# A change to a kernel

A Trainium2 kernel in raw Bass. Each change is traced through the code before it is run; then its result is given, and at the end why.

## The inputs

From the reference program:

~~~python
D_MODEL = 1024
BATCH = 1
SEQ = 1024
DEPTH = 1
DEC_BATCH = 8
DEC_SEQ = 1
PAST_LEN = 2048
PAGE_SIZE = 128
N_HEADS = 8
KV_HEADS = 2
HEADS_PER_GROUP = N_HEADS // KV_HEADS
HEAD_DIM = 64
Q_DIM = N_HEADS * HEAD_DIM
KV_DIM = KV_HEADS * HEAD_DIM
CMP_LEN = 32
CMP_STRIDE = 16
CMP_HID = 2 * HEAD_DIM
SEL_LEN = 64
N_SEL_BLOCKS = 16
WINDOW = 512
Q_BLOCK = 128
GM_GROUPS = 4
GM_CHUNK = 128
GM_DIM = D_MODEL // 2
GM_GROUP_DIM = GM_DIM // GM_GROUPS
D_FF = -(-8 * D_MODEL // (3 * 256)) * 256
PLE_DIM = 256
N_BUCKETS = 32
MAX_DISTANCE = 128
EPS = 1e-6
NEG_INF = -1e30
FORCE_SCORE = 1e6
IN_DIM = Q_DIM + 6 * KV_DIM + 3 * N_HEADS + 2 * GM_DIM + 2 * D_MODEL
kernel_name = 'nsa_gmlp_parallel_hybrid_step'
~~~

The reference program's inputs, by name, type and shape:

~~~text
x_prompt: float32 [1, 1024, 1024]
x_sample: float32 [8, 1, 1024]
cache_cmp_kv: float32 [1, 160, 128, 2, 2, 64]
cache_slc_kv: float32 [1, 160, 128, 2, 2, 64]
state_win_kv: float32 [1, 8, 512, 2, 2, 64]
page_table: int32 [8, 16]
p_prompt: float32 [1, 1, 1024, 256]
p_sample: float32 [1, 8, 1, 256]
rel_bias: float32 [32, 8]
ln_mix_pre: float32 [1, 1024]
w_in: float32 [1, 1024, 4376]
cmp_pe_k: float32 [1, 32, 64]
cmp_w1_k: float32 [1, 2048, 128]
cmp_w2_k: float32 [1, 128, 64]
cmp_pe_v: float32 [1, 32, 64]
cmp_w1_v: float32 [1, 2048, 128]
cmp_w2_v: float32 [1, 128, 64]
gm_ln_g: float32 [1, 512]
gm_ln_b: float32 [1, 512]
gm_ws: float32 [1, 4, 128, 128]
gm_bs: float32 [1, 4, 128]
w_branch_nsa: float32 [1, 512, 1024]
w_branch_gm: float32 [1, 512, 1024]
w_out: float32 [1, 1024, 1024]
ln_mix_post: float32 [1, 1024]
ln_ffn_pre: float32 [1, 1024]
w_ffn_gate: float32 [1, 1024, 2816]
w_ffn_up: float32 [1, 1024, 2816]
w_ffn_down: float32 [1, 2816, 1024]
ln_ffn_post: float32 [1, 1024]
w_ple: float32 [1, 256, 1024]
w_ple_gate: float32 [1, 1024, 1024]
ln_ple_post: float32 [1, 1024]
~~~

## The kernel

This version passes the check below. Parts that the changes do not touch are left out, as marked.

~~~python
import itertools
from contextlib import ExitStack
import concourse.bass as bass
from concourse import mybir
F32 = mybir.dt.float32
F32R = mybir.dt.float32r
I32 = mybir.dt.int32
ALU = mybir.AluOpType
ACT = mybir.ActivationFunctionType
AX = mybir.AxisListType.X
P = 128
D = 1024
T = 1024
B = 8
N = T + B
NT = 3
NW = N // NT
DC = D // P
TT = T // P
# ... lines 20 to 26 left out
NSEL = 33
# ... lines 28 to 42 left out
class Stage:
# ... lines 44 to 48 left out
    def sems(self, names):
        new = [self.k.nc.alloc_semaphore(f"{self.name}_{n}") for n in names.split()]
        self.mine += new
        return new
    def psum(self, what, shape):
        return self.stack.enter_context(self.k.nc.psum_tensor(f"{self.name}_{what}", shape, F32))
# ... lines 55 to 59 left out
def build(nc, g, out, scratch, kept):
    with ExitStack() as ctx:
# ... lines 62 to 66 left out
        sizes = {"X": DC * N, "H": DC * N, "Z": 21360, "W": 2048, "CW": 4096}
# ... lines 68 to 74 left out
        k.X = place("X", "X", [P, DC, N])
        k.HL = place("HL", "X", [P, DC, N], F32R)
        k.Hr = place("Hr", "H", [P, DC * N])
        k.HH = place("HH", "H", [P, DC, N], F32R)
# ... lines 79 to 81 left out
        k.XL = place("XL", "Z", [P, DC, N], F32R)
# ... lines 83 to 85 left out
        k.E = sb("E", [P, 5632])
        k.R1 = sb("R1", [P, N])
        k.ident = sb("ident", [P, P])
        k.ones = sb("ones", [P, P])
        k.gains = sb("gains", [P, 5, DC])
# ... lines 91 to 97 left out
        k.KH = place("KH", "W", [P, 2, 2, T], F32R)
        k.KL = place("KL", "W", [P, 2, T], F32R, 4096)
# ... lines 100 to 115 left out
        k.F = chunks(k.Z[:, 2 * FP * N:(2 * FP + 8) * N], 8)
        k.sq = chunks(k.E[:, 2 * N:4 * N], 2)
        k.ssq = k.E[:, 4 * N:5 * N]
        k.wfull = [ctx.enter_context(nc.semaphore(f"weights_full_{i}")) for i in range(2)]
        k.wcount = [0, 0]
        k.vtok = k.E[:, 0:9 * GM].rearrange("p (t f) -> p t f", f=GM)
        k.KC = k.E[:, 0:9 * P].rearrange("p (b n) -> p b n", b=9)
        k.VC = k.E[:, 9 * P:18 * P].rearrange("p (b n) -> p b n", b=9)
        k.QS8 = k.Hr[:, 8192:8256].rearrange("p (b h) -> p b h", b=B)
        k.OC = k.E[:, 5176:5240].rearrange("p (b h) -> p b h", b=B)
        k.BB = k.ON[:, 0:2, 0:704]
        k.S = samples(k.ONr[:, 2 * N:2 * N + 704])
        k.unit = k.ONr[:, 704:832]
        k.GT = k.ONr[:, 832:960]
        k.cmp_past = [k.ONr[:, 0:4096], k.Hr[:, 0:4096]]
        k.w1 = k.CW[:].rearrange("p (kv c m) -> p kv c m", kv=2, c=16)
        k.cmp_gathered = [ctx.enter_context(nc.semaphore(f"cmp_gathered_{i}")) for i in range(2)]
        k.w1_in = ctx.enter_context(nc.semaphore("w1_in"))
        k.kv_stored = ctx.enter_context(nc.semaphore("kv_stored"))
        xr = k.X[:].rearrange("p c t -> p (c t)")
        k.past = [x[:, 4096 * i:4096 * (i + 1)] for x in (xr, k.Hr) for i in range(2)]
        k.gathered = [ctx.enter_context(nc.semaphore(f"gathered_{i}")) for i in range(4)]
        k.NB = k.E[:, 2304:4352].rearrange("p (h j) -> p h j", h=H)
        k.BC = k.E[:, 4352:5304].rearrange("p (h m) -> p h m", h=H)
        k.WM = k.E[:, 5304:5432]
        k.used = []
        load_x(k)
        project(k)
        compress(k)
        forget_semaphores(k)
        select_blocks(k)
        sample_attention(k)
        bias_tables(k)
        prompt_attention(k)
        forget_semaphores(k)
# ... lines 151 to 159 stand in the diff
    with Stage(k, "load") as st:
        xtok = k.Z[:, 0:9 * D].rearrange("p (t f) -> p t f", f=D)
        ps = st.psum("ps", [P, 4, 1024])
        x_in = st.sems(" ".join(f"x_in_{t}" for t in range(9)))
        eye_in, const_in, ones_set, transposed, copied_even, copied_odd, rel_in, rel_sub, pid_in, pid_mul, squared = st.sems(
            "eye_in const_in ones_set transposed copied_even copied_odd rel_in rel_sub pid_in pid_mul squared")
        SQ = [k.Hr[:, D * t:D * (t + 1)] for t in range(TT)] + [k.E[:, 0:D]]
        w = g["w_in"]
        pid1 = st.stack.enter_context(nc.sbuf_tensor("pid1", [P, B + 1], I32))
        far = st.stack.enter_context(nc.sbuf_tensor("far", [32, H], F32))
        copied = (copied_even, copied_odd)
        block = st.block()
        @block.sync
        def _(sp):
            sp.dma_start(k.ident[:], g["eye"]).then_inc(eye_in, 16)
            for t in range(TT):
                sp.dma_start(xtok[:, t, :], g["x_prompt"][t * P:(t + 1) * P, :]).then_inc(x_in[t], 16)
                if t == 5:
                    sp.dma_start(xtok[0:B, TT, :], g["x_sample"]).then_inc(x_in[TT], 16)
                    sp.dma_start(k.W[:, 0, :, :], weight(w, KV0)).then_inc(k.wfull[0], 16)
            sp.dma_start(k.W[:, 1, :, :], weight(w, KV0 + P)).then_inc(k.wfull[1], 16)
            for i, n in enumerate(("ln_mix_pre", "ln_mix_post", "ln_ffn_pre", "ln_ffn_post", "ln_ple_post")):
                sp.dma_start(k.gains[:, i, :], g[n].rearrange("a (c p) -> p (a c)", p=P),
                             allow_slow_non_contiguous=True).then_inc(const_in, 16)
            sp.wait_ge(const_in, 5 * 16)
        @block.scalar
        def _(act):
# ... lines 187 to 194 left out
            for t in (0, 1, 2, 3, 4, 5, 8, 6, 7):
                m = P if t < TT else B
                act.wait_ge(x_in[t], 16)
                nc.scalar.activation(SQ[t][0:m], xtok[0:m, t, :], ACT.Square, accum_out=k.tiny[0:m, t:t + 1]).then_inc(squared, 1)
                if t % 2:
                    act.wait_ge(transposed, t + 1)
                    nc.scalar.activation(k.XA[:, :, t * P:(t + 1) * P], ps[:, t % 4].rearrange("p (c t) -> p c t", c=DC),
                                         ACT.Copy).then_inc(copied_odd, 1)
            act.wait_ge(copied_odd, 4)
            act.wait_ge(squared, 9)
        @block.gpsimd
        def _(pool):
            pool.wait_ge(pid_in, 17 * 16)
            nc.gpsimd.tensor_scalar(pid1[:, 0:B], pid1[:, 0:B], 8, None, ALU.mult).then_inc(pid_mul, 1)
            pool.wait_ge(pid_mul, 1)
            nc.gpsimd.tensor_tensor(k.pid[:], pid1[:, 0:B], pid1[:, B:B + 1].to_broadcast([P, B]),
                                    ALU.add).then_inc(pid_mul, 1)
            pool.wait_ge(pid_mul, 2)
        @block.tensor
        def _(pe):
            pe.wait_ge(eye_in, 16)
            for t in range(9):
                m = P if t < TT else B
                pe.wait_ge(x_in[t], 16)
                if t >= 4:
                    pe.wait_ge(copied[t % 2], t // 2 - 1)
                for c in range(DC):
                    last = nc.tensor.transpose(ps[:, t % 4, c * P:c * P + m], xtok[0:m, t, c * P:(c + 1) * P],
                                               k.ident[0:m, 0:m])
                last.then_inc(transposed, 1)
        @block.vector
        def _(dve):
# ... lines 227 to 229 left out
            for t in range(0, 9, 2):
                m = P if t < TT else B
                dve.wait_ge(transposed, t + 1)
                nc.vector.tensor_copy(k.XA[:, :, t * P:t * P + m],
                                      ps[:, t % 4].rearrange("p (c t) -> p c t", c=DC)[:, :, 0:m]).then_inc(copied_even, 1)
            dve.wait_ge(rel_in, 32)
            nc.vector.tensor_tensor(k.relb[0:32, :], k.relb[0:32, :], far[:], ALU.subtract).then_inc(rel_sub, 1)
            dve.wait_ge(rel_sub, 1)
            dve.wait_ge(ones_set, 3)
            dve.wait_ge(copied_even, 5)
# ... lines 240 to 243 left out
class SquareSum:
    def __init__(self, k, st):
        self.k = k
        self.go, self.squared, self.summed = st.sems("ssq_go ssq_squared ssq_summed")
    def start(self, dve):
        dve.sem_inc(self.summed, 1)
        dve.wait_ge(self.summed, 1)
        self.k.nc.vector.memset(self.k.ssq, 0.0).then_inc(self.summed, 1)
    def square(self, act, chunk, m, s):
        act.wait_ge(self.summed, m + 1)
        act.sem_inc(self.go, 1)
        self.k.nc.scalar.activation(tokens(self.k.sq[:, s, :]), chunk, ACT.Square).then_inc(self.squared, 1)
    def add(self, dve, m, s):
        k = self.k
        dve.wait_ge(self.squared, m + 1)
        dve.wait_ge(self.summed, m + 2)
        k.nc.vector.tensor_tensor(k.ssq, k.ssq, k.sq[:, s, :], ALU.add).then_inc(self.summed, 1)
def norm_stage(k, name, src, residual=None, onto=None, spill=False, known=False):
    nc = k.nc
    with Stage(k, name) as st:
        ps = st.psum("ps", [P, NT, 512])
        squared, summed, mean, inverse, root, scaled, added_pool, added, spilled = st.sems(
            "squared summed mean inverse root scaled added_pool added spilled")
        sq, ssq = k.sq, k.ssq
        rstd = k.E[:, 0:N]
        ring = chunks(k.E[:, N:5 * N], 4)
# ... lines 270 to 274 left out
        def _(sp):
            if spill:
                sp.dma_start(k.kept, k.X[:].rearrange("p c t -> p (c t)")).then_inc(spilled, 16)
                sp.wait_ge(spilled, 16)
        @block.scalar
        def _(act):
            for c in range(0 if known else DC):
                if c >= 2:
                    act.wait_ge(summed, c - 1)
                nc.scalar.activation(sq[:, c % 2, :], src[:, c, :], ACT.Square).then_inc(squared, 1)
            act.wait_ge(inverse, 2)
            nc.scalar.activation(rstd, rstd, ACT.Sqrt).then_inc(root, 1)
        @block.tensor
        def _(pe):
            if not known:
                pe.wait_ge(summed, DC)
            for n in range(NT):
                last = nc.tensor.matmul(ps[:, n, 0:NW], k.ones[:], ssq[:, n * NW:(n + 1) * NW], start=True, stop=True)
            last.then_inc(mean, 1)
        @block.vector
        def _(dve):
            for c in range(0 if known else DC):
                dve.wait_ge(squared, c + 1)
                if c == 0:
                    nc.vector.tensor_copy(ssq, sq[:, 0, :]).then_inc(summed, 1)
                else:
                    dve.wait_ge(summed, c)
                    nc.vector.tensor_tensor(ssq, ssq, sq[:, c % 2, :], ALU.add).then_inc(summed, 1)
            dve.wait_ge(mean, 1)
            nc.vector.tensor_scalar(tokens(rstd), ps[:, :, 0:NW], EPS, None, ALU.add).then_inc(inverse, 1)
            dve.wait_ge(inverse, 1)
            nc.vector.reciprocal(rstd, rstd).then_inc(inverse, 1)
            dve.wait_ge(root, 1)
            if residual is None:
                return
            gain = k.gains[:, residual, :]
            def add(c):
                dve.wait_ge(scaled, c + 1)
                nc.vector.tensor_tensor(k.X[:, c, :], onto[:, c, :], ring[:, c % 4, :], ALU.add).then_inc(added, 1)
            for c in range(DC):
# ... lines 315 to 319 left out
                nc.vector.scalar_tensor_tensor(out=ring[:, c % 4, :], in0=src[:, c, :], scalar=gain[:, c:c + 1],
                                               in1=rstd, op0=ALU.mult, op1=ALU.mult).then_inc(scaled, 1)
                if c and c - 1 not in on_pool:
                    add(c - 1)
            add(DC - 1)
            dve.wait_ge(added, DC - len(on_pool))
        @block.gpsimd
        def _(pool):
            if residual is not None:
                for n, c in enumerate(on_pool):
                    pool.wait_ge(scaled, c + 1)
                    nc.gpsimd.tensor_tensor(k.X[:, c, :], onto[:, c, :], ring[:, c % 4, :], ALU.add).then_inc(added_pool, 1)
                pool.wait_ge(added_pool, len(on_pool))
class NormSplit:
    def __init__(self, k, st, gain, rstd):
        self.k, self.gain, self.rstd = k, gain, rstd
        self.scaled, self.hi_done, self.lo_done = st.sems("h_scaled h_hi h_lo")
        self.ring = chunks(k.E[:, 2 * N:5 * N], 3)
    def vector(self, dve):
        k, nc = self.k, self.k.nc
        def scale(c):
            if c >= 3:
                dve.wait_ge(self.lo_done, c - 2)
            nc.vector.scalar_tensor_tensor(out=self.ring[:, c % 3, :], in0=k.X[:, c, :], scalar=k.gains[:, self.gain, c:c + 1],
                                           in1=self.rstd, op0=ALU.mult, op1=ALU.mult).then_inc(self.scaled, 1)
        scale(0)
        scale(1)
        for c in range(DC):
            dve.wait_ge(self.hi_done, c + 1)
            nc.vector.tensor_tensor(k.HL[:, c, :], self.ring[:, c % 3, :], k.HH[:, c, :].bitcast(F32),
                                    ALU.subtract).then_inc(self.lo_done, 1)
            if c + 2 < DC:
                scale(c + 2)
    def scalar(self, act):
        for c in range(DC):
            act.wait_ge(self.scaled, c + 1)
            self.k.nc.scalar.activation(self.k.HH[:, c, :], self.ring[:, c % 3, :], ACT.Copy).then_inc(self.hi_done, 1)
class GainSplit:
    def __init__(self, k, st, gain, src):
        self.k, self.gain, self.src = k, gain, src
        self.hi_done, self.lo_done = st.sems("h_hi h_lo")
    def scalar(self, act, c):
        k = self.k
        k.nc.scalar.activation(k.HH[:, c, :], self.src[:, c, :], ACT.Copy, scale=k.gains[:, self.gain, c:c + 1]).then_inc(self.hi_done, 1)
    def vector(self, dve, c):
        k = self.k
        dve.wait_ge(self.hi_done, c + 1)
        k.nc.vector.scalar_tensor_tensor(out=k.HL[:, c, :], in0=self.src[:, c, :], scalar=k.gains[:, self.gain, c:c + 1],
                                         in1=k.HH[:, c, :].bitcast(F32), op0=ALU.mult, op1=ALU.subtract).then_inc(self.lo_done, 1)
def weight(ap, at, cols=P):
    return ap[:, bass.ds(at, cols)].rearrange("(c p) m -> p c m", p=P)
def row_sums(k, ps, sq, first=True, last=True):
    for t in range(9):
        m = P if t < TT else B
        x = k.nc.tensor.matmul(ps[0:m, t:t + 1], sq[:, t * P:t * P + m], k.ones[:, 0:1], start=first, stop=last)
    return x
def row_spread(k, flat, rs):
    for t in range(9):
        m = P if t < TT else B
        x = k.nc.tensor.matmul(flat[:, t * P:t * P + m], rs[0:m, t:t + 1].to_broadcast([m, P]), k.ident[0:m, 0:m], start=True, stop=True)
    return x
class RowRoot:
    def __init__(self, k, st, name):
        self.k = k
        self.rs = k.tiny[:, 0:9]
        self.cleared, self.mean, self.inverse, self.rooted = st.sems(" ".join(f"{name}_{x}" for x in ("cleared", "mean", "inverse", "rooted")))
    def clear(self, dve):
        self.k.nc.vector.memset(self.rs[:, TT:TT + 1], 1.0).then_inc(self.cleared, 1)
    def vector(self, dve, ps):
        nc = self.k.nc
        dve.wait_ge(self.cleared, 1)
        dve.wait_ge(self.mean, 1)
        nc.vector.tensor_scalar(self.rs[:, 0:TT], ps[:, 0:TT], EPS, None, ALU.add).then_inc(self.inverse, 1)
        nc.vector.tensor_scalar(self.rs[0:B, TT:TT + 1], ps[0:B, TT:TT + 1], EPS, None, ALU.add).then_inc(self.inverse, 1)
        dve.wait_ge(self.inverse, 2)
        nc.vector.reciprocal(self.rs, self.rs).then_inc(self.inverse, 1)
    def scalar(self, act):
        act.wait_ge(self.inverse, 3)
        self.k.nc.scalar.activation(self.rs, self.rs, ACT.Sqrt).then_inc(self.rooted, 1)
# ... lines 399 to 404 left out
def split_tile(k, acc, s, ws, hi, lo, nk, first=0, more=False, wait=None):
# ... lines 406 to 408 left out
        for part, src in ((0, hi), (0, lo), (1, hi)):
# ... lines 410 to 413 left out
def split_weights(k, pool, s, ws, nk, hi_done, count, split_done):
    w = k.W[:, s, 0:nk, :]
    k.nc.gpsimd.tensor_copy(k.WS[:, ws, 0, 0:nk, :], w).then_inc(hi_done, 1)
    pool.wait_ge(hi_done, count + 1)
    k.nc.gpsimd.tensor_tensor(k.WS[:, ws, 1, 0:nk, :], w, k.WS[:, ws, 0, 0:nk, :].bitcast(F32),
                              ALU.subtract).then_inc(split_done, 1)
def project(k):
    nc, g, out, w = k.nc, k.g, k.out, k.g["w_in"]
    NG = 4
    with Stage(k, "proj") as st:
        acc = st.psum("acc", [P, 2, NT, 512])
        tp = st.psum("tp", [P, 2, 512])
        mm_done, acc_free, acted, tr_done, tp_free, hi_done, split_done, split_half, inverse, rooted, spilled, samples_copied = st.sems(
            "mm_done acc_free acted tr_done tp_free hi_done split_done split_half inverse rooted spilled samples_copied")
        gm_in, w_turned, w_masked, stats, norm, v_ready, biased, gated, smp_t, smp, v_stored = st.sems(
            "gm_in w_turned w_masked stats norm v_ready biased gated smp_t smp v_stored")
        h = GainSplit(k, st, 0, k.XA)
        rs = k.tiny[:, 0:9]
# ... lines 432 to 449 left out
        turned = [x for x in users if x[0] in ("kv", "gate", "v")]
# ... lines 451 to 509 left out
        def _(pool):
            pool.wait_ge(k.wfull[0], base[0] + full[0])
            for b in range(2):
                c = slice(4 * b, 4 * b + 4)
                nc.gpsimd.tensor_copy(k.WS[:, 0, 0, c, :], k.W[:, 0, c, :]).then_inc(hi_done, 1)
                pool.wait_ge(hi_done, b + 1)
                nc.gpsimd.tensor_tensor(k.WS[:, 0, 1, c, :], k.W[:, 0, c, :], k.WS[:, 0, 0, c, :].bitcast(F32),
                                        ALU.subtract).then_inc(split_half if b == 0 else split_done, 1)
# ... lines 518 to 523 left out
            pool.wait_ge(gated, NG)
# ... lines 525 to 527 left out
        def _(pe):
            def turn(x):
# ... lines 530 to 535 left out
                for q in range(3):
# ... lines 537 to 544 left out
                    last.then_inc(tr_done, 1)
            def spread():
                pe.wait_ge(rooted, 1)
                for q in range(3):
# ... lines 549 to 557 left out
                    last.then_inc(tr_done, 1)
            for u, x in enumerate(users):
                kind, i = x
                if kind == "gm":
# ... lines 562 to 565 left out
                    flat = acc[:, u % 2].rearrange("p n w -> p (n w)")
# ... lines 567 to 579 left out
                if j == 0:
                    pe.wait_ge(split_half, 1)
                    split_tile(k, acc, 0, 0, k.HH, k.HL, 4, more=True, wait=(pe, h.lo_done))
# ... lines 583 to 597 left out
        def _(act):
            def copy(x):
                n = 3 + 3 * turned.index(x)
                kind, i = x
                for q in range(3):
                    act.wait_ge(tr_done, n + q + 1)
                    src = tp[:, (n + q) % 2, :]
# ... lines 605 to 647 left out
        def _(dve):
            def evacuate(u):
# ... lines 650 to 652 left out
                src, r = acc[:, u % 2, :, 0:NW], tokens(k.R1[:])
# ... lines 654 to 666 left out
            def mixed(u):
# ... lines 668 to 738 left out
def compress(k):
    nc, g = k.nc, k.g
    with Stage(k, "cmp") as st:
        tp = st.psum("tp", [P, 4, 512])
# ... lines 743 to 745 left out
        prompt_in, regrouped_k, regrouped_v, w_in, w2_cleared, w2_placed, pe_done, pe_copied, tr_done, tp_copied, pre_done, silu_done, kv_done, kv_copied, vc_cleared = st.sems(
            "prompt_in regrouped_k regrouped_v w_in w2_cleared w2_placed pe_done pe_copied tr_done tp_copied pre_done silu_done kv_done kv_copied vc_cleared")
        G = [x.rearrange("p (r f) -> p r f", r=16) for x in k.cmp_past]
# ... lines 749 to 885 left out
def select_blocks(k):
    nc, g = k.nc, k.g
    R = B * H
    with Stage(k, "sel") as st:
        ps = st.psum("ps", [P, 8, 512])
        cleared, q_placed, const_in, scored, negated, exped, inverted, scaled, turned, turned_out, imp1, imp1_out, imp, imp_out, placed, out_c, ranked, row, widened, mask_turned, mask_out, bias_out, tables, cleared_self, oc_out, lg, qf = st.sems(
# ... lines 892 to 903 left out
        S = room(128, R)[:, 0:NCS]
# ... lines 905 to 909 left out
        SC = room(36, R)[:, 0:NSEL]
        before = room(NSEL * NSEL, R)
# ... lines 912 to 916 left out
        spread = room(2 * P, 24).rearrange("p (r n) -> p r n", r=2)
# ... lines 918 to 967 left out
        def _(dve):
# ... lines 969 to 1015 left out
            one = SC.unsqueeze(1).to_broadcast([R, NSEL, NSEL])
# ... lines 1017 to 1049 left out
def sample_attention(k):
    nc, g = k.nc, k.g
    with Stage(k, "smp") as st:
        tp = st.psum("tp", [P, 4, 512])
# ... lines 1054 to 1057 left out
        tr_done, copied_even, copied_odd, scored, added, maxed, max_turned, max_out, diag, max_spread, centred, exped, summed, sum_spread, inverted, factor, p_ready, pv_done, o_cleared, o_copied, o_turned, o_done, turn_now = st.sems(
            "tr_done copied_even copied_odd scored added maxed max_turned max_out diag max_spread centred exped summed sum_spread "
            "inverted factor p_ready pv_done o_cleared o_copied o_turned o_done turn_now")
        copied = (copied_even, copied_odd)
        G = [x.rearrange("p (r f) -> p r f", r=16) for x in k.past]
        GW = k.CW[:].rearrange("p (j r f) -> p j r f", j=4, r=4)
# ... lines 1064 to 1067 left out
        M1, dg, L1, F = (k.ONr[:, o + 64 * i:o + 64 * (i + 1)] for i in range(4))
# ... lines 1069 to 1100 left out
        def _(pe):
            with pe.Fori(0, 2) as i:
                for u in range(20):
# ... lines 1104 to 1110 left out
                    for x in range(4):
                        src = G[j][:, 4 * q + x, 0:P] if q < 4 else GW[:, j, x, 0:P]
# ... lines 1113 to 1151 left out
        def _(dve):
# ... lines 1153 to 1155 left out
            with dve.Fori(0, 2) as i:
                def add(pair):
# ... lines 1158 to 1210 left out
        ps = st.psum("ps", [P, 4, 512])
# ... lines 1212 to 1286 left out
def prompt_attention(k):
    nc = k.nc
    S = 8 * TT
    with Stage(k, "att") as st:
        sS = st.psum("slc", [P, 1024])
        sW = st.psum("win", [P, 1024])
        tp = st.psum("tp", [P, 3, 512])
# ... lines 1294 to 1297 left out
        flat = [k.Hr[:, 3584:5376], k.Hr[:, 5376:7168]]
# ... lines 1299 to 1316 left out
        copied = {"act": act_copied, "dve": dve_copied}
# ... lines 1318 to 1323 left out
        def turned(s, j):
# ... lines 1325 to 1424 left out
        def _(act):
# ... lines 1426 to 1441 left out
            def copies(s, groups):
                for q in groups:
                    if copier[g0[s] + q][0] == "act":
# ... lines 1445 to 1447 left out
                        dst, src = evacuate(s, q)
# ... lines 1449 to 1478 left out
        def _(dve):
            def queries(i):
# ... lines 1481 to 1487 left out
                for gr in range(2):
                    own, other = slice(gr * HD, (gr + 1) * HD), slice((1 - gr) * HD, (2 - gr) * HD)
                    dve.wait_ge(q_hi, 2 * i + gr + 1)
                    nc.vector.scalar_tensor_tensor(out=QT[other, i % 2, :, gr, :], in0=q[own], scalar=-1.0,
                                                   in1=QT[own, i % 2, :, gr, :].bitcast(F32), op0=ALU.mult,
                                                   op1=ALU.subtract).then_inc(q_ready, 1)
# ... lines 1494 to 1550 left out
            def copies(s):
                for q in range(ng[s]):
                    if copier[g0[s] + q][0] == "dve":
# ... lines 1554 to 1556 left out
                        dst, src = evacuate(s, q)
                        nc.vector.tensor_copy(dst, src).then_inc(dve_copied, 1)
# ... lines 1559 to 1576 left out
def merge(k):
    nc, g, w = k.nc, k.g, k.g["w_in"]
    with Stage(k, "merge") as st:
        acc = st.psum("acc", [P, 2, NT, 512])
        mm = st.sems("gates_done branch_done")
        scaled, sig, gated, merged, slot_open, hi_done, split_done, slot_ok = st.sems(
# ... lines 1583 to 1592 left out
        def _(sp):
            with sp.Fori(0, 8) as m:
                for j in range(2):
# ... lines 1596 to 1599 left out
                    if j == 0:
                        for gr in range(2):
                            sp.dma_start(k.W[gr * HD:(gr + 1) * HD, 1, 0:4, :], nsa[gr][:, :, bass.ds(m * P, P)]).then_inc(k.wfull[1], 16)
# ... lines 1603 to 1607 left out
        def _(pe):
            pe.sem_inc(mm[0], 1)
            pe.sem_inc(mm[1], 1)
            with pe.Fori(0, 8) as m:
                for j in range(2):
                    pe.wait_ge(split_done, 2 * m + j + 2)
                    pe.wait_ge(scaled, 2 * m + j + 2)
                    split_tile(k, acc, 0, j, k.HH, k.HL, DC, wait=(pe, h.lo_done) if j == 0 else None).then_inc(mm[0], 1)
                    pe.wait_ge(k.wfull[1], 48 * m + base[1] + (32, 48)[j])
                    pe.wait_ge(gated, 2 * m + j + 2)
                    gemm_tile(k, acc, 1, (k.ON, k.OG)[j], 4).then_inc(mm[1], 1)
        @block.gpsimd
        def _(pool):
            pool.sem_inc(split_done, 1)
            with pool.Fori(0, 8) as m:
                for j in range(2):
                    pool.wait_ge(k.wfull[0], 32 * m + base[0] + 16 * j + 16)
                    pool.wait_ge(scaled, 2 * m + j + 1)
                    pool.sem_inc(slot_ok, 1)
                    split_weights(k, pool, 0, j, DC, hi_done, 2 * m + j, split_done)
            pool.wait_ge(k.wfull[0], base[0] + 8 * 32 + 16)
            pool.wait_ge(scaled, 2 + 15)
            split_weights(k, pool, 0, 0, DC, hi_done, 16, split_done)
        @block.scalar
        def _(act):
            for c in range(DC):
                h.scalar(act, c)
            with act.Fori(0, 8) as m:
                for j in range(2):
                    act.wait_ge(scaled, 2 * m + j + 3)
                    nc.scalar.activation(SA[:, j, :], SA[:, j, :], ACT.Sigmoid).then_inc(sig, 1)
        @block.vector
        def _(dve):
            dve.sem_inc(gated, 2)
            dve.sem_inc(scaled, 2)
# ... lines 1643 to 1645 left out
            with dve.Fori(0, 8) as m:
                dve.wait_ge(merged, m + 1)
                for j in range(2):
                    dve.wait_ge(mm[0], 2 * m + j + 2)
                    dve.wait_ge(gated, 2 * m + j + 1)
                    nc.vector.tensor_tensor(tokens(SA[:, j, :]), acc[:, 0, :, 0:NW], tokens(k.R1[:]), ALU.mult).then_inc(scaled, 1)
                    dve.wait_ge(sig, 2 * m + j + 1)
                    dve.wait_ge(mm[1], 2 * m + j + 2)
                    nc.vector.tensor_tensor(tokens(TM[:, j, :]), tokens(SA[:, j, :]), acc[:, 1, :, 0:NW], ALU.mult).then_inc(gated, 1)
                dve.wait_ge(gated, 2 * m + 4)
                nc.vector.tensor_tensor(k.MT[:, bass.ds(m, 1), :].rearrange("p a t -> p (a t)"), TM[:, 0, :], TM[:, 1, :],
                                        ALU.add).then_inc(merged, 1)
            dve.wait_ge(merged, 9)
def one(ap, m):
    return tokens(ap[:, bass.ds(m, 1), :].rearrange("p a t -> p (a t)"))
def out_projection(k):
    nc, g = k.nc, k.g
    with Stage(k, "out") as st:
        acc = st.psum("acc", [P, 2, NT, 512])
        mm_done, acc_free, hi_done, split_done, m_hi, m_lo, x_back = st.sems(
            "mm_done acc_free hi_done split_done m_hi m_lo x_back")
        squares = SquareSum(k, st)
# ... lines 1668 to 1681 left out
        def _(pool):
            for m in range(1, 8):
# ... lines 1684 to 1686 left out
                split_weights(k, pool, m % 2, m % 2, DC, hi_done, m - 1, split_done)
        @block.tensor
        def _(pe):
            for m in range(8):
# ... lines 1691 to 1694 left out
                split_tile(k, acc, m % 2, m % 2, k.HH, k.HL, DC, wait=(pe, m_lo) if m == 0 else None).then_inc(mm_done, 1)
        @block.scalar
        def _(act):
            for c in range(DC):
                nc.scalar.activation(k.HH[:, c, :], k.MT[:, c, :], ACT.Copy).then_inc(m_hi, 1)
            for m in range(8):
                act.wait_ge(mm_done, m + 1)
                squares.square(act, acc[:, m % 2, :, 0:NW], m, m % 2)
                nc.scalar.activation(tokens(k.MX[:, m, :]), acc[:, m % 2, :, 0:NW], ACT.Copy).then_inc(acc_free, 1)
            act.wait_ge(acc_free, 8)
        @block.vector
        def _(dve):
            for c in range(DC):
                dve.wait_ge(m_hi, c + 1)
                nc.vector.tensor_tensor(k.HL[:, c, :], k.MT[:, c, :], k.HH[:, c, :].bitcast(F32), ALU.subtract).then_inc(m_lo, 1)
            squares.start(dve)
            for m in range(8):
                squares.add(dve, m, m % 2)
            dve.wait_ge(squares.summed, DC + 2)
def ffn(k):
    nc, g = k.nc, k.g
    with Stage(k, "ffn") as st:
        acc = st.psum("acc", [P, 2, NT, 512])
        aux = st.psum("aux", [P, 2, 512])
        gate_done, up_done, silu_done, gated, down_done, acc_free, hi_done, split_done, slot_ok, a_hi, a_lo, x_back, scaled, rescaled, spread, mixed, x_new, squared2, summed2, r_copied, spilled, zeroed = st.sems(
            "gate_done up_done silu_done gated down_done acc_free hi_done split_done slot_ok a_hi a_lo x_back scaled rescaled spread mixed x_new squared2 summed2 r_copied spilled zeroed")
        done = (gate_done, up_done)
        free = (scaled, gated)
        SL = k.E[:, 0:N]
        GU = k.E[:, N:2 * N]
        h = GainSplit(k, st, 2, k.MT)
        roots = [RowRoot(k, st, "mix"), RowRoot(k, st, "pre")]
        zeros = k.E[:, 5400:5409]
        flat = acc[:, 1].rearrange("p n w -> p (n w)")[:, 0:N]
        squares = SquareSum(k, st)
        base = list(k.wcount)
        parts = []
        for p, nf in enumerate(FFN_PARTS):
# ... lines 1733 to 1738 left out
        def _(sp):
# ... lines 1740 to 1748 left out
            sp.wait_ge(gate_done, sum(FFN_PARTS) + 1)
            sp.wait_ge(up_done, sum(FFN_PARTS) + 1)
            sp.dma_start(k.X[:].rearrange("p c t -> p (c t)"), k.kept).then_inc(x_back, 16)
            sp.wait_ge(x_back, 16)
        @block.gpsimd
        def _(pool):
            pool.sem_inc(split_done, 2)
            for nf, m0, t0, s0, d0 in parts:
                for s in range(2):
                    pool.wait_ge(k.wfull[s], base[s] + 16 * s0 + 16)
                    pool.wait_ge(down_done, d0 + s + 1)
                    split_weights(k, pool, s, s, DC, hi_done, t0 + s, split_done)
                with pool.Fori(1, nf) as m:
                    for s in range(2):
                        pool.wait_ge(k.wfull[s], 16 * m + (base[s] + 16 * s0 + 16))
                        pool.wait_ge(done[s], m + (m0 + 1))
                        pool.sem_inc(slot_ok, 1)
                        split_weights(k, pool, s, s, DC, hi_done, 2 * m + (t0 + s), split_done)
                for s in range(2):
                    pool.wait_ge(k.wfull[s], base[s] + 16 * (s0 + nf) + 16)
                    pool.wait_ge(done[s], m0 + nf + 1)
                    split_weights(k, pool, s, s, nf, hi_done, t0 + 2 * nf + s, split_done)
                with pool.Fori(1, 4) as i:
                    for s in range(2):
                        pool.wait_ge(k.wfull[s], 16 * i + (base[s] + 16 * (s0 + nf) + 16))
                        pool.wait_ge(down_done, 2 * i + (d0 + s + 1))
                        pool.sem_inc(slot_ok, 1)
                        split_weights(k, pool, s, s, nf, hi_done, 2 * i + (t0 + 2 * nf + s), split_done)
        def first_tile(pe):
            row_sums(k, aux[:, 0, 0:9], k.ssq).then_inc(roots[0].mean, 1)
            pe.wait_ge(roots[0].rooted, 1)
            row_spread(k, flat, roots[0].rs).then_inc(spread, 1)
            pe.wait_ge(zeroed, 1)
            nc.tensor.matmul(aux[:, 1, 0:9], k.ident[:], zeros, start=True, stop=False)
            pe.wait_ge(split_done, 3)
            for c in range(DC):
                pe.wait_ge(h.lo_done, c + 1)
                last = split_tile(k, acc, 0, 0, k.HH, k.HL, c + 1, first=c, more=c < DC - 1)
                if c == DC - 1:
                    last.then_inc(gate_done, 1)
                pe.wait_ge(squared2, c + 1)
                row_sums(k, aux[:, 1, 0:9], k.sq[:, c % 2, :], first=False, last=False).then_inc(summed2, 1)
            nc.tensor.matmul(aux[:, 1, 0:9], k.ident[:], zeros, start=False, stop=True).then_inc(roots[1].mean, 1)
            pe.wait_ge(roots[1].rooted, 1)
            pe.wait_ge(mixed, DC)
            row_spread(k, flat, roots[1].rs).then_inc(spread, 1)
            pe.wait_ge(r_copied, 1)
        @block.tensor
        def _(pe):
            pe.sem_inc(gate_done, 1)
            pe.sem_inc(up_done, 1)
            pe.sem_inc(down_done, 2)
            for nf, m0, t0, s0, d0 in parts:
                for s in range(2):
# ... lines 1803 to 1807 left out
                    split_tile(k, acc, s, s, k.HH, k.HL, DC).then_inc(done[s], 1)
                with pe.Fori(1, nf) as m:
                    for s in range(2):
                        pe.wait_ge(split_done, 2 * m + (t0 + s + 3))
                        pe.wait_ge(free[s], m + (m0 + 1))
                        split_tile(k, acc, s, s, k.HH, k.HL, DC).then_inc(done[s], 1)
                for s in range(2):
                    pe.wait_ge(split_done, t0 + 2 * nf + s + 3)
                    pe.wait_ge(free[s], m0 + nf + 1)
                    if s == 0:
                        pe.wait_ge(a_lo, m0 + nf)
                        split_tile(k, acc, s, s, k.AH, k.AL, nf - 1, more=True)
                        pe.wait_ge(a_lo, m0 + nf + 1)
                        split_tile(k, acc, s, s, k.AH, k.AL, nf, first=nf - 1).then_inc(down_done, 1)
                    else:
                        split_tile(k, acc, s, s, k.AH, k.AL, nf).then_inc(down_done, 1)
                with pe.Fori(1, 4) as i:
                    for s in range(2):
                        pe.wait_ge(split_done, 2 * i + (t0 + 2 * nf + s + 3))
                        pe.wait_ge(acc_free, 2 * i + (d0 + s + 1))
                        split_tile(k, acc, s, s, k.AH, k.AL, nf).then_inc(down_done, 1)
        @block.scalar
        def _(act):
# ... lines 1831 to 1833 left out
            for c in range(DC):
                act.wait_ge(x_new, c + 1)
# ... lines 1836 to 1841 left out
            act.wait_ge(spread, 2)
            nc.scalar.activation(k.R1[:], flat, ACT.Copy).then_inc(r_copied, 1)
            act.wait_ge(spilled, 16)
            for nf, m0, t0, s0, d0 in parts:
                with act.Fori(0, nf) as m:
                    act.wait_ge(scaled, m + (m0 + 2))
                    nc.scalar.activation(SL, SL, ACT.Silu).then_inc(silu_done, 1)
                    act.wait_ge(gated, m + (m0 + 2))
                    nc.scalar.activation(one(k.AH, m), tokens(GU), ACT.Copy).then_inc(a_hi, 1)
                if d0 == 0:
                    with act.Fori(0, 4) as i:
                        for s in range(2):
                            act.wait_ge(down_done, 2 * i + s + 3)
                            nc.scalar.activation(one(k.F, 2 * i + s), acc[:, s, :, 0:NW], ACT.Copy).then_inc(acc_free, 1)
                if nf + m0 == sum(FFN_PARTS):
                    with act.Fori(0, 4) as i:
                        for s in range(2):
                            act.wait_ge(acc_free, 2 * i + (d0 + s + 3))
                            squares.square(act, one(k.F, 2 * i + s), 2 * i + s, s)
        @block.vector
        def _(dve):
            dve.sem_inc(gated, 1)
            dve.sem_inc(scaled, 1)
            dve.sem_inc(a_lo, 1)
            nc.vector.memset(zeros, 0.0).then_inc(zeroed, 1)
            roots[0].clear(dve)
            roots[0].vector(dve, aux[:, 0, 0:9])
            dve.wait_ge(spread, 1)
            for c in range(DC + 1):
                if c < DC:
                    nc.vector.scalar_tensor_tensor(out=k.MX[:, c, :], in0=k.MX[:, c, :], scalar=k.gains[:, 1, c:c + 1], in1=flat,
                                                   op0=ALU.mult, op1=ALU.mult).then_inc(mixed, 1)
                    dve.wait_ge(mixed, c + 1)
                    nc.vector.tensor_tensor(k.MT[:, c, :], k.MT[:, c, :], k.MX[:, c, :], ALU.add).then_inc(x_new, 1)
                if c:
                    dve.wait_ge(x_new, c)
                    h.vector(dve, c - 1)
            roots[1].clear(dve)
# ... lines 1880 to 1882 left out
            for nf, m0, t0, s0, d0 in parts:
                with dve.Fori(0, nf) as m:
                    dve.wait_ge(gate_done, m + (m0 + 2))
                    dve.wait_ge(gated, m + (m0 + 1))
                    nc.vector.tensor_tensor(tokens(SL), acc[:, 0, :, 0:NW], tokens(k.R1[:]), ALU.mult).then_inc(scaled, 1)
                    dve.wait_ge(silu_done, m + (m0 + 2))
                    nc.vector.tensor_tensor(SL, SL, k.R1[:], ALU.mult).then_inc(rescaled, 1)
                    dve.wait_ge(rescaled, m + (m0 + 1))
                    dve.wait_ge(up_done, m + (m0 + 2))
                    dve.wait_ge(a_lo, m + (m0 + 1))
                    nc.vector.tensor_tensor(tokens(GU), tokens(SL), acc[:, 1, :, 0:NW], ALU.mult).then_inc(gated, 1)
                    dve.wait_ge(a_hi, m + (m0 + 1))
                    nc.vector.tensor_tensor(one(k.AL, m), tokens(GU), one(k.AH, m).bitcast(F32), ALU.subtract).then_inc(a_lo, 1)
                last_part = nf + m0 == sum(FFN_PARTS)
                if last_part:
                    squares.start(dve)
                if d0:
                    with dve.Fori(0, 4) as i:
                        for s in range(2):
                            dve.wait_ge(down_done, 2 * i + (d0 + s + 3))
                            dve.wait_ge(acc_free, 2 * i + (d0 - 8 + s + 3))
                            nc.vector.tensor_tensor(one(k.F, 2 * i + s), one(k.F, 2 * i + s), acc[:, s, :, 0:NW],
                                                    ALU.add).then_inc(acc_free, 1)
                            if last_part:
                                squares.add(dve, 2 * i + s, s)
            dve.wait_ge(acc_free, 8 * len(parts) + 2)
            dve.wait_ge(squares.summed, DC + 2)
def ple(k):
    nc, g = k.nc, k.g
# ... lines 1912 to 1923 stand in the diff
        block = st.block()
        @block.sync
        def _(sp):
            sp.dma_start(ptok[:, 0:TT, :], g["p_prompt"].rearrange("(t p) f -> p t f", p=P)).then_inc(p_in, 16)
            sp.dma_start(ptok[0:B, TT, :], g["p_sample"]).then_inc(p_in, 16)
            with sp.Fori(0, 8) as m:
                sp.wait_ge(split_done, m + 1)
                sp.dma_start(k.W[:, 0, 0:8, :], weight(g["w_ple_gate"], m * P)).then_inc(k.wfull[0], 16)
                sp.wait_ge(e_done, m + 1)
                sp.dma_start(k.W[:, 1, 0:2, :], weight(g["w_ple"], m * P)).then_inc(k.wfull[1], 16)
        @block.tensor
# ... lines 1935 to 1940 stand in the diff
                    n = 3 * c + q
                    if n >= 2:
                        pe.wait_ge(tr_copied, n - 1)
                    if q < 2:
                        for t in range(4):
                            last = nc.tensor.transpose(tp[:, n % 2, t * P:(t + 1) * P], ptok[:, 4 * q + t, c * P:(c + 1) * P], k.ident[:])
                    else:
                        last = nc.tensor.transpose(tp[:, n % 2, 0:B], ptok[0:B, TT, c * P:(c + 1) * P], k.ident[0:B, 0:B])
                    last.then_inc(tr_done, 1)
            pe.wait_ge(tr_copied, 6)
            with pe.Fori(0, 8) as m:
# ... lines 1952 to 1957 stand in the diff
        @block.gpsimd
        def _(pool):
            pool.sem_inc(split_done, 1)
            with pool.Fori(0, 8) as m:
                pool.wait_ge(k.wfull[0], 16 * m + base[0] + 16)
                pool.wait_ge(gate_done, m + 1)
                pool.sem_inc(slot_ok, 1)
                split_weights(k, pool, 0, 0, DC, hi_done, m, split_done)
# ... lines 1966 to 1972 stand in the diff
                act.wait_ge(gated, m + 1)
# ... lines 1974 to 1991 stand in the diff
                dve.wait_ge(e_done, m + 2)
                nc.vector.tensor_tensor(one(k.F, m), tokens(SA), acc[:, 1, :, 0:NW], ALU.mult).then_inc(gated, 1)
                squares.add(dve, m, 0)
            dve.wait_ge(gated, 9)
            dve.wait_ge(squares.summed, DC + 2)
# ... lines 1997 to 2031 stand in the diff
                    sp.dma_start(k.out["y_s"], yt[0:B, TT, :]).then_inc(stores, 16)
            sp.wait_ge(stores, 9 * 16)
def _bucket(dist):
    import numpy as np
    dist = np.asarray(dist)
    near = np.maximum(dist, 0)
    ratio = np.log(np.maximum(near, 1).astype(np.float32) / np.float32(16)) / np.float32(np.log(128 / 16))
    large = np.minimum(16 + (ratio * 16).astype(np.int32), 31)
    return np.where(dist < 0, 32, np.where(near < 16, near, large))
def _one_hot(dist):
    import numpy as np
    b = _bucket(dist)
    return np.ascontiguousarray((np.arange(33).reshape((33,) + (1,) * b.ndim) == b[None]).astype(np.float32))
def _constants():
    import numpy as np
    f = np.float32
    i, j = np.arange(128)[:, None], np.arange(128)[None, :]
    n33 = np.arange(33)
    row = np.arange(64)
    kk = np.arange(24)
    ci, sj = np.arange(127)[:, None] * 16, n33[None, :] * 64
    r = np.arange(16)[:, None]
    wr, wn = np.arange(4)[:, None], np.arange(128)[None, :]
    smp = np.concatenate([2048 - (16 * np.arange(127) + 31), np.zeros(8, int), (512 - 4 * wn - wr).ravel(),
# ... lines 2056 to 2109 left out
~~~

## The check

Each version is built for the chip and then run in the instruction-level simulator with its race detector on. The run must end, and the outputs must be finite and agree with the reference within bounds. A version can fail by a data race, a semaphore race, a deadlock, NaN or inf, wrong values, a read of memory that it has not written, or a refusal by the build. The simulator fills memory that was never written with NaN and refuses most reads of bytes that still belong to an earlier tile.

## Change 1, to the kernel above

~~~diff
--- before.py
+++ after.py
@@ -151,9 +151,7 @@
         merge(k)
         out_projection(k)
         ffn(k)
-        norm_stage(k, "ffn_post", k.F, residual=3, onto=k.X, known=True)
         ple(k)
-        norm_stage(k, "ple_post", k.F, residual=4, onto=k.X, known=True)
         store_y(k)
 def load_x(k):
     nc, g = k.nc, k.g
@@ -1912,12 +1910,14 @@
     with Stage(k, "ple") as st:
         acc = st.psum("acc", [P, 2, NT, 512])
         tp = st.psum("tp", [P, 2, 512])
-        p_in, tr_done, tr_copied, gate_done, e_done, sig, gated, hi_done, split_done, slot_ok, x_hi, x_lo = st.sems(
-            "p_in tr_done tr_copied gate_done e_done sig gated hi_done split_done slot_ok x_hi x_lo")
-        ptok = k.E[:, 2 * N:2 * N + 9 * 256].rearrange("p (t f) -> p t f", f=256)
+        p_in, tr_done, tr_copied, gate_done, e_done, sig, gated, hi_done, split_done, slot_ok, spread, mixed, x_new, x_hi, x_lo, scaled = st.sems(
+            "p_in tr_done tr_copied gate_done e_done sig gated hi_done split_done slot_ok spread mixed x_new x_hi x_lo scaled")
+        ptok = k.E[:, 0:9 * 256].rearrange("p (t f) -> p t f", f=256)
         pT = chunks(k.Z[:, 8 * N:10 * N], 2)
         SA = k.E[:, 0:N]
         squares = SquareSum(k, st)
+        root = RowRoot(k, st, "post")
+        flat = acc[:, 1].rearrange("p n w -> p (n w)")[:, 0:N]
         base = list(k.wcount)
         for s in range(2):
             k.wcount[s] += 8 * 16
@@ -1935,6 +1935,9 @@
         def _(pe):
             pe.sem_inc(gate_done, 1)
             pe.sem_inc(e_done, 1)
+            row_sums(k, acc[:, 0, 0, 0:9], k.ssq).then_inc(root.mean, 1)
+            pe.wait_ge(root.rooted, 1)
+            row_spread(k, flat, root.rs).then_inc(spread, 1)
             pe.wait_ge(p_in, 32)
             for c in range(2):
                 for q in range(3):
@@ -1952,6 +1955,7 @@
                 pe.wait_ge(split_done, m + 2)
                 pe.wait_ge(sig, m + 1)
                 split_tile(k, acc, 0, 0, k.HH, k.XL, DC, wait=(pe, x_lo)).then_inc(gate_done, 1)
+                pe.wait_ge(mixed, DC)
                 pe.wait_ge(k.wfull[1], 16 * m + base[1] + 16)
                 pe.wait_ge(gated, m + 1)
                 gemm_tile(k, acc, 1, pT, 2).then_inc(e_done, 1)
@@ -1966,7 +1970,14 @@
         @block.scalar
         def _(act):
             act.sem_inc(sig, 1)
+            root.scalar(act)
             for c in range(DC):
+                if c < 6:
+                    f, q = c // 3, c % 3
+                    act.wait_ge(tr_done, c + 1)
+                    a, w = (q * 512, 512) if q < 2 else (T, B)
+                    nc.scalar.activation(pT[:, f, a:a + w], tp[:, c % 2, 0:w], ACT.Copy).then_inc(tr_copied, 1)
+                act.wait_ge(x_new, c + 1)
                 nc.scalar.activation(k.HH[:, c, :], k.X[:, c, :], ACT.Copy).then_inc(x_hi, 1)
             with act.Fori(0, 8) as m:
                 act.wait_ge(gate_done, m + 2)
@@ -1974,18 +1985,23 @@
                 nc.scalar.activation(tokens(SA), acc[:, 0, :, 0:NW], ACT.Sigmoid).then_inc(sig, 1)
                 act.wait_ge(gated, m + 2)
                 squares.square(act, one(k.F, m), m, 0)
+                act.wait_ge(squares.squared, m + 1)
+                nc.scalar.activation(one(k.F, m), one(k.F, m), ACT.Copy, scale=k.gains[:, 4, bass.ds(m, 1)]).then_inc(scaled, 1)
         @block.vector
         def _(dve):
             dve.sem_inc(gated, 1)
-            for c in range(DC):
-                dve.wait_ge(x_hi, c + 1)
-                nc.vector.tensor_tensor(k.XL[:, c, :], k.X[:, c, :], k.HH[:, c, :].bitcast(F32), ALU.subtract).then_inc(x_lo, 1)
-            for c in range(2):
-                for q in range(3):
-                    n = 3 * c + q
-                    dve.wait_ge(tr_done, n + 1)
-                    a, w = (q * 512, 512) if q < 2 else (T, B)
-                    nc.vector.tensor_copy(pT[:, c, a:a + w], tp[:, n % 2, 0:w]).then_inc(tr_copied, 1)
+            root.clear(dve)
+            root.vector(dve, acc[:, 0, 0, 0:9])
+            dve.wait_ge(spread, 1)
+            for c in range(DC + 1):
+                if c < DC:
+                    nc.vector.scalar_tensor_tensor(out=k.F[:, c, :], in0=k.F[:, c, :], scalar=k.gains[:, 3, c:c + 1], in1=flat,
+                                                   op0=ALU.mult, op1=ALU.mult).then_inc(mixed, 1)
+                    dve.wait_ge(mixed, c + 1)
+                    nc.vector.tensor_tensor(k.X[:, c, :], k.X[:, c, :], k.F[:, c, :], ALU.add).then_inc(x_new, 1)
+                if c:
+                    dve.wait_ge(x_hi, c)
+                    nc.vector.tensor_tensor(k.XL[:, c - 1, :], k.X[:, c - 1, :], k.HH[:, c - 1, :].bitcast(F32), ALU.subtract).then_inc(x_lo, 1)
             squares.start(dve)
             with dve.Fori(0, 8) as m:
                 dve.wait_ge(sig, m + 2)
@@ -1997,35 +2013,46 @@
 def store_y(k):
     nc = k.nc
     with Stage(k, "store") as st:
-        ps = st.psum("ps", [P, 4, 1024])
-        turned, copied_even, copied_odd, stores = st.sems("turned copied_even copied_odd stores")
-        copied = (copied_even, copied_odd)
+        ps = st.psum("ps", [P, 2, 2, 1024])
+        turned, scaled, summed, stores = st.sems("turned scaled summed stores")
+        root = RowRoot(k, st, "root")
         yt = k.Z[:, 0:9 * D].rearrange("p (t f) -> p t f", f=D)
+        mean = ps[:, 1, 1, 0:9]
         block = st.block()
         @block.tensor
         def _(pe):
+            row_sums(k, mean, k.ssq).then_inc(root.mean, 1)
             for t in range(9):
                 m = P if t < TT else B
-                if t >= 4:
-                    pe.wait_ge(copied[t % 2], t // 2 - 1)
-                for c in range(DC):
-                    last = nc.tensor.transpose(ps[0:m, t % 4, c * P:(c + 1) * P], k.X[:, c, t * P:t * P + m], k.ident[:])
+                if t == 1:
+                    pe.wait_ge(root.inverse, 2)
+                if t >= 2:
+                    pe.wait_ge(summed, t - 1)
+                for j, src in enumerate((k.X, k.F)):
+                    for c in range(DC):
+                        last = nc.tensor.transpose(ps[0:m, t % 2, j, c * P:(c + 1) * P], src[:, c, t * P:t * P + m], k.ident[:])
                 last.then_inc(turned, 1)
         @block.vector
         def _(dve):
-            for t in range(0, 9, 2):
+            root.clear(dve)
+            root.vector(dve, mean)
+            for t in range(9):
                 m = P if t < TT else B
                 dve.wait_ge(turned, t + 1)
-                nc.vector.tensor_copy(yt[0:m, t, :], ps[0:m, t % 4, :]).then_inc(copied_even, 1)
+                dve.wait_ge(scaled, t + 1)
+                nc.vector.tensor_tensor(yt[0:m, t, :], yt[0:m, t, :], ps[0:m, t % 2, 0], ALU.add).then_inc(summed, 1)
         @block.scalar
         def _(act):
-            for t in range(1, 9, 2):
+            root.scalar(act)
+            act.wait_ge(root.rooted, 1)
+            for t in range(9):
+                m = P if t < TT else B
                 act.wait_ge(turned, t + 1)
-                nc.scalar.activation(yt[:, t, :], ps[:, t % 4, :], ACT.Copy).then_inc(copied_odd, 1)
+                nc.scalar.activation(yt[0:m, t, :], ps[0:m, t % 2, 1], ACT.Copy, scale=root.rs[0:m, t:t + 1]).then_inc(scaled, 1)
         @block.sync
         def _(sp):
             for t in range(9):
-                sp.wait_ge(copied[t % 2], t // 2 + 1)
+                sp.wait_ge(summed, t + 1)
                 if t < TT:
                     sp.dma_start(k.out["y_p"][t * P:(t + 1) * P, :], yt[:, t, :]).then_inc(stores, 16)
                 else:
~~~

### Trace

**Step 1. The diff, hunk by hunk.**
- `build`: both trailing `norm_stage` calls go. `ple` follows `ffn`, and `store_y` follows `ple`.
- `ple` names: adds `spread mixed x_new scaled`, moves `ptok` to `E[0:2304]`, adds `RowRoot` "post" on `tiny[0:9]`, and adds `flat` over `acc[:,1]`.
- `ple` tensor: `row_sums` into `acc[:,0,0,0:9]`, `row_spread` into `flat`, and a wait on `mixed`.
- `ple` scalar: `root.scalar`, six `tp`→`pT` copies, HH gated by `x_new`, and an in-place scale of F by gain 4.
- `ple` vector: root, F scaled by gain 3 and `flat`, X update, XL.
- `store_y`: PSUM `[P,2,2,1024]`, X and F both turned, rows of F scaled by the root and added.

**Step 2. Placement in E.** With N = 1032, `ssq` is `E[4128:5160]` and `sq[0]` is `E[2064:3096]`. The old `ptok` at 2064 to 4368 would have destroyed `ssq`, which is now read. The new one spans 0 to 2304. It overlaps SA and 240 columns of `sq[0]`. The first sigmoid into SA waits `gate_done, m + 2`, which the PE reaches after its `ptok` transposes and after `pe.wait_ge(tr_copied, 6)`. The first square follows that sigmoid. Neither overwrites live `ptok`.

**Step 3. Root in `ple`.** `ssq` comes from `ffn`, whose DVE ends with `dve.wait_ge(squares.summed, DC + 2)`. `row_sums` writes bank 0 and increments `mean`. DVE waits `cleared` 1 and `mean` 1, brings `inverse` to 2, then the reciprocal brings it to 3. ACT waits 3 and increments `rooted`, and only then does the PE spread. `flat` is 1032 columns over banks 3, 4, 5, split 512, 512, 8. No 128-wide matmul crosses a bank, since slices start at multiples of 128. Column 8 is read only on partitions 0:8, and the memset supplies the others in `rs`.

**Step 4. Could the prologue deadlock?** PE transpose n = 0, 1 needs no copy; n = 2 waits `tr_copied` 1. ACT c = 0 waits `tr_done` 1, copies, then waits `x_new` 1. DVE c = 0 supplies it after `spread`, which the PE issued before the transposes. At c = 1 DVE gives `x_new` 2, then waits `x_hi` 1, which ACT gives from `x_new` 1. At c = 5 the last copy brings `tr_copied` to 6. At c = 8 DVE waits `x_hi` 8. The cycle stays open.

**Step 5. PSUM use there.** DVE reads banks 3 to 5 while the PE writes `tp` or banks 0 to 2. Does the first `gemm_tile` into `acc[:,1]` overtake DVE? `pe.wait_ge(mixed, DC)` orders it after all eight reads. Bank 0's mean was read before `rooted`, hence before the first gate tile. ACT reads `tp[c%2]`, and the PE reuses it only after the matching `tr_copied`.

**Step 6. F and Z.** XL is `Z[0:8N]` and pT is `Z[8N:10N]`. F begins at `2*FP*N`; FP is not printed. The reference's D_FF 2816 is 22 tiles, and fitting Z bounds FP by 6. The unchanged pT and F coexist in the passing `ple`, where pT is live while F is written, so F must start at 10N = 10320 or above. `yt` ends at 9216, below F, so the new simultaneous use in `store_y` does not overlap.

**Step 7. The `ple` loop.** m = 0: DVE writes F[0], bringing `gated` to 2. ACT waits 2, squares F[0] into `sq[0]`, waits `squared` 1, then scales F[0] in place, bringing `scaled` to 1. m = 3: `gated` 5, `squared` 4, `scaled` 4. m = 7: `gated` 9, `squared` 8, `scaled` 8. DVE reads only `sq` after the square, so the sum still uses unscaled F. This matches the intended formula. The scale operand is a `[P,1]` SBUF slice of `gains` with a register offset. A per-partition pointer is permitted; the Trainium skill does not say whether a register-held address is refused there.

**Step 8. Who waits for the last scale?** Nothing in `ple` waits `scaled`: PE, pool, sync and DVE name other semaphores. DVE's end, `dve.wait_ge(gated, 9)` and `dve.wait_ge(squares.summed, DC + 2)`, covers the square of F[7], but the scale is issued after that square's `squared` reaches 8. ACT runs off its stream with the write of F[7] possibly in flight. Before the change, ACT's last instruction was the square, which DVE waited for. Elsewhere an engine waits for its own tail: `act.wait_ge(squared, 9)` in `load_x`, `act.wait_ge(acc_free, 8)` in `out_projection`, `pool.wait_ge(pid_mul, 2)`. Those lines suggest that the stage boundary alone is not relied upon. The body of `Stage.block` is left out. "PSUM — Partial Sum Buffer" in the Trainium skill warns that a sequencer instruction waits only for earlier instructions to be dispatched, so a boundary without a drain proves nothing about the completion of an instruction that nothing has waited for.

**Step 9. The read it meets.** In `store_y` at t = 0 the PE runs `src[:, c, t * P:t * P + m]` for `k.F` up to c = 7. Before that it issues `row_sums` and waits for nothing. For t = 0 no wait on ACT exists: the first is `pe.wait_ge(root.inverse, 2)` at t = 1, which is DVE's. ACT's write of F[7] and this read have no printed semaphore between them. For c = 0 to 6, ACT's later waits do not give the PE any order either, except through later ACT increments that are observed: `sig` by the PE, or the next squares by DVE.

**Step 10. `store_y` otherwise.** PSUM is 4096 fp32, or 16 KiB, all eight banks. The mean sits in bank 6. t = 1 overwrites it after both DVE reads, which `inverse` 2 proves. t = 2 waits `summed` 1, and that add waited `scaled` 1, so banks 0 to 3 are free of both readers. At t = 8 the PE waits `summed` 7. DVE takes one PSUM input and one SBUF input, which is legal. ACT waits `rooted` before its first scale. Stores wait `summed, t + 1`, reaching 9.

**Step 11. Weighing.** The banks, roots, values and counts close. The forecast rests on the unwaited in-place write of F[7], which the PE of the next stage reads: a data race, unless the unprinted block exit drains the engines. The dynamic scale operand is a smaller risk of refusal. If the boundary does drain, the version should pass.

Verdict before the run: it fails with a data race (chance of passing: 44 in 100).

### Result

The version passed the check. It also gave the right result on a Trainium2 chip.

## Why change 1 passed

A near version failed with a data race:

~~~text
RaceCondition: Single-core race (core 0)
WRITE(E) without proper synchronization with prior op READ(E) which is PE instruction #11291, but this WRITE is only synchronized with PE instructions through #11290. The current op is SDMA packets on HWDGE queue of SP (qSPDynamicHW) engines 0,1,2,3,4,5,6,7 (#209 on engine 0).
Prior Instruction I-13490 :  PE Matmult out=[dt.float32@ple_acc_set:[[3072, 128], [1, 1]]] in=[dt.float32@ones_set:[[128, 128], [1, 1]], dt.float32@E_set+4128:[[5632, 128], [1, 128]]] start_tensor_calc=True stop_tensor_calc=True tile_size=(128, 128) tile_position=(0, 0) 
[cut]
~~~

From that version to this one:

~~~diff
--- before.py
+++ after.py
@@ -1913,5 +1913,5 @@
         p_in, tr_done, tr_copied, gate_done, e_done, sig, gated, hi_done, split_done, slot_ok, spread, mixed, x_new, x_hi, x_lo, scaled = st.sems(
             "p_in tr_done tr_copied gate_done e_done sig gated hi_done split_done slot_ok spread mixed x_new x_hi x_lo scaled")
-        ptok = k.E[:, 2 * N:2 * N + 9 * 256].rearrange("p (t f) -> p t f", f=256)
+        ptok = k.E[:, 0:9 * 256].rearrange("p (t f) -> p t f", f=256)
         pT = chunks(k.Z[:, 8 * N:10 * N], 2)
         SA = k.E[:, 0:N]
~~~

The easiest place to break is the token load at the start of `ple`. The change removes the `norm_stage` that read `ssq` before `ple`, so `row_sums(k, acc[:, 0, 0, 0:9], k.ssq)` now reads it inside `ple`. SP issues the `ptok` DMAs there with no wait.

With N = 1032, `k.ssq` is columns 4128 to 5160 of E. The near version's `ptok` began at `2 * N` and covered 2064 to 4368, so it overlapped `ssq` by 240 columns. The message names this pair: an SDMA WRITE(E) from SP's queue against a PE matmul reading `E_set+4128`. The only differing line is `ptok = k.E[:, 0:9 * 256]`. It ends at 2304, below 4128, so no order is needed.

The new overlaps are ordered. SA and `sq[0]` are written only after `gate_done`, which PE raises after `pe.wait_ge(tr_copied, 6)`, past every read of `ptok`. In the earlier kernel the old placement was harmless: the preceding norm stage had read `ssq`, and `squares.start` cleared it only after the `tr_done` waits.

The rule is that bytes shared by a DMA and an engine, where at least one of the two writes them, need an order or must be disjoint. It comes from the message and the code. The chip's right result is separate evidence.

The trace in hindsight. The forecast was wrong. Step 2 found the risk that mattered and closed it. Step 8 went wrong on `nc.scalar.activation(one(k.F, m), one(k.F, m), ACT.Copy, ...).then_inc(scaled, 1)`: it assumed that a stage end might leave this write in flight. The skill page it cited concerns an increment placed on a trailing nop and says nothing about how a block ends, so it could not support a race. The clean race-detector run means that the boundary likely orders completion.

The printed `merge` hinted at this. Pool's last `split_weights(k, pool, 0, 0, DC, hi_done, 16, split_done)` brings `split_done` to 18, while PE's last wait there is for 17 and Pool ends without a wait, so the passing code also appears to leave a tail to the boundary.

Step 9 also blurred chunks 0 to 6. ScalarE is strict FIFO, and each later square, which DVE awaits, follows the earlier scale, so only F[7] lacked a later observed ACT instruction. The placements and counts in the other steps hold on recount.

To carry over. When a read of a shared scratch buffer moves into a later stage, compare its column range with every DMA which that stage issues without a wait. A missing final wait supports a race forecast only once the stage boundary is shown not to order completion.
